# A change to a kernel

A Trainium2 kernel in raw Bass. Each change is traced through the code before it is run; then its result is given, and at the end why.

## The inputs

From the reference program:

~~~python
D_MODEL = 1024
BATCH = 1
SEQ = 512
DEPTH = 2
CHUNK = 64
N_MIXERS = 2
N_MLSTM = (DEPTH + 1) // 2
N_RGLRU = DEPTH // 2
ML_HEADS = 8
ML_QK_DIM = D_MODEL // 2 // ML_HEADS
ML_V_DIM = D_MODEL // ML_HEADS
ML_QK = ML_HEADS * ML_QK_DIM
ML_V = ML_HEADS * ML_V_DIM
ML_IN = 2 * ML_QK + 2 * ML_V + 2 * ML_HEADS
GATE_CAP = 15.0
ML_M_INIT = -1e30
LRU_WIDTH = D_MODEL
LRU_BLOCKS = 4
LRU_BLOCK = LRU_WIDTH // LRU_BLOCKS
CONV_WIDTH = 4
LRU_C = 8.0
_FF_RAW = -(-8 * D_MODEL // 3)
D_FF = -(-_FF_RAW // 256) * 256
EPS = 1e-6
kernel_name = "hybrid_mlstm_rglru_trunk"
~~~

The reference program's inputs, by name, type and shape:

~~~text
x: float32 [1, 512, 1024]
ml_w_in: float32 [1, 1024, 3088]
ml_b_if: float32 [1, 16]
ml_head_norm: float32 [1, 1024]
ml_w_out: float32 [1, 1024, 1024]
lru_w_in: float32 [1, 1024, 2048]
lru_conv_w: float32 [1, 4, 1024]
lru_conv_b: float32 [1, 1024]
lru_w_gate_a: float32 [1, 4, 256, 256]
lru_b_gate_a: float32 [1, 1024]
lru_w_gate_x: float32 [1, 4, 256, 256]
lru_b_gate_x: float32 [1, 1024]
lru_lambda: float32 [1, 1024]
lru_w_out: float32 [1, 1024, 1024]
norm_pre_mix: float32 [2, 1024]
norm_post_mix: float32 [2, 1024]
norm_pre_ffn: float32 [2, 1024]
norm_post_ffn: float32 [2, 1024]
ffn_w_gate: float32 [2, 1024, 2816]
ffn_w_up: float32 [2, 1024, 2816]
ffn_w_down: float32 [2, 2816, 1024]
~~~

## The kernel

This version passes the check below. Parts that the changes do not touch are left out, as marked.

~~~python
from contextlib import ExitStack
import numpy as np
import concourse.bass as bass
import concourse.mybir as mybir
F32 = mybir.dt.float32
F32R = mybir.dt.float32r
ALU = mybir.AluOpType
ACT = mybir.ActivationFunctionType
P = 128
D = 1024
S = 512
KT = D // P
TT = S // P
HALF = S // 2
# ... lines 15 to 21 left out
CONV = 4
FF = 2816
FT = FF // P
# ... lines 25 to 33 left out
N_U = N_DOWN0 + 2 * KT
# ... lines 35 to 41 left out
V_PREMIX, V_POSTMIX, V_PREFFN, V_POSTFFN, V_HEAD, V_CONVW, V_CONVB, V_LAM, V_BA = (
# ... lines 43 to 47 left out
def build(nc, a, out):
    ctx = ExitStack()
    with ctx:
# ... lines 51 to 56 left out
        vt = sb("vt", [P, P])
        vx = sb("vx", [P, KT])
        ident = sb("ident", [P, P])
        ones = sb("ones", [P, P])
# ... lines 61 to 73 left out
        accy = sb("accy", [P, S])
        hsq = sb("hsq", [P, KT, HALF])
        diag = sb("diag", [P, 2, P])
        sil = sb("sil", [P, 2, S])
        prod = sb("prod", [P, 2, S])
        region = free[0]
        acth = sb("acth", [P, FT, S], F32R)
        actl = sb("actl", [P, FT, S], F32R)
# ... lines 82 to 113 left out
        upad = sb("upad", [P, KT, CONV - 1 + S + 1])
# ... lines 115 to 120 left out
        lamc = sb("lamc", [P, 6, KT])
# ... lines 122 to 127 left out
        bank = [ctx.enter_context(nc.psum_tensor(f"bank{i}", [P, 512], F32))[:, :] for i in range(8)]
        M = bank[:4]
        SUM = bank[4:6]
        ROW = bank[6:8]
        def sem(name):
            return ctx.enter_context(nc.semaphore(name))
# ... lines 134 to 152 left out
        ysum = sem("ysum")
        ymean = sem("ymean")
        yroot = sem("yroot")
        ydiag = sem("ydiag")
        yrow = sem("yrow")
# ... lines 158 to 163 stand in the diff
        hdiag = sem("hdiag")
        hrow = sem("hrow")
        xf = sem("xf")
        xh = sem("xh")
        xl_v = sem("xl_v")
        xl = sem("xl")
        row_in = sem("row_in")
        gate_in = sem("gate_in")
        up_in = sem("up_in")
# ... lines 173 to 175 left out
        silu = sem("silu")
        prod_done = sem("prod_done")
        act_h = sem("act_h")
        act_l = sem("act_l")
# ... lines 180 to 207 left out
        upz = sem("upz")
# ... lines 209 to 225 left out
        lam_a = sem("lam_a")
        lam_v = sem("lam_v")
# ... lines 228 to 245 left out
        def item_ready(bd, i):
            n, base = first_block[bd], done_before[bd]
# ... lines 248 to 269 left out
        def gate_ready(layer, b, j, m):
            nu = (N_UP0, N_UP1)[layer]
# ... lines 272 to 278 left out
        def _(sp):
            def load(n, src, c=BC, slot=None, wait=None, landed=None):
                s = n % 2 if slot is None else slot
                if wait is None:
                    wait = n - 1 if n >= 2 else None
                if wait is not None:
# ... lines 285 to 313 left out
            def ffn(layer, nu, nd):
                wg, wu = rows(a["ffn_w_gate"][layer]), rows(a["ffn_w_up"][layer])
                wd = rows(a["ffn_w_down"][layer])
                with sp.Fori(0, FP) as j:
                    load(0, wg[:, :, bass.ds(j * BC, BC)], slot=0, wait=nu + 2 * j - 1)
                    load(1, wu[:, :, bass.ds(j * BC, BC)], slot=1, wait=nu + 2 * j)
                with sp.Fori(0, KT) as m:
                    load(0, wd[:, 0:DKT, bass.ds(m * P, P)], c=P, slot=0, wait=nd + 2 * m - 1)
                    load(1, wd[:, DKT:FT, bass.ds(m * P, P)], c=P, slot=1, wait=nd + 2 * m)
            ffn(0, N_UP0, N_DOWN0)
            for n in range(4):
                load(N_U + n, w_lru[:, :, D + n * BC:D + (n + 1) * BC])
# ... lines 326 to 340 left out
        def _(act):
            def hi(n, c=2048, slot=None, landed=None, used=None):
                s = n % 2 if slot is None else slot
                act.wait_ge(raw_in[s], 16 * (n // 2 + 1) if landed is None else landed)
                if used is None:
                    used = n - 1 if n >= 2 else None
                if used is not None:
                    act.wait_ge(w_used, used)
                act.activation(wh[s][:, 0:c], raw[s][:, 0:c], ACT.Copy).then_inc(hi_done, 1)
            def item(bd, i, bk, m0, nm, t0, nt, acc):
                act.wait_ge(*item_ready(bd, i))
                src = bank[bk][:, 0:nm * nt].rearrange("p (m t) -> p m t", m=nm)
                sq = sqy[:, 0:nm * nt].rearrange("p (m t) -> p m t", m=nm)
                act.activation(y[:, m0, t0:t0 + nt] if nm == 1 else y[:, m0:m0 + nm, t0:t0 + nt],
                               bank[bk][:, 0:nt] if nm == 1 else src, ACT.Copy)
                act.wait_ge(item_acc, acc)
                act.activation(sqy[:, 0:nt] if nm == 1 else sq,
                               bank[bk][:, 0:nt] if nm == 1 else src, ACT.Square).then_inc(item_out, 1)
            def items(bd, which, lst):
# ... lines 360 to 376 stand in the diff
                    act.activation(xsh[:, k, q * HALF:(q + 1) * HALF], y[:, k, q * HALF:(q + 1) * HALF],
                                   ACT.Copy).then_inc(xh, 1)
            def ffn(layer, nu, nd):
# ... lines 380 to 395 stand in the diff
                        hi(0, c, slot=0, landed=16 * ((nd + 2) // 2 + 1 + t) + 32 * i, used=nd + 1 + 2 * t + 4 * i)
                        hi(1, c, slot=1, landed=16 * ((nd + 2) // 2 + 1 + t) + 32 * i, used=nd + 2 + 2 * t + 4 * i)
                        down_item(bd, i, t)
                hi(nd + 14, c)
                hi(nd + 15, c)
# ... lines 401 to 403 left out
                act.activation(y[:, bass.ds(2 * i + t, 1), :].rearrange("p a t -> p (a t)"), bank[t][:, :], ACT.Copy)
                act.wait_ge(item_acc, accs_before[bd] + 1 + 2 * i + t)
                act.activation(sqy[:, :], bank[t][:, :], ACT.Square).then_inc(item_out, 1)
            def boundary(bd, lst, n, g):
# ... lines 408 to 414 stand in the diff
            for j in range(TT):
                act.wait_ge(x_in[j], 16)
                act.activation(y[:, 2 * j:2 * j + 2, :], xin[:, j, :].rearrange("p (a t) -> p a t", a=2),
                               ACT.Square, accum_out=small[:, 16 + j:17 + j]).then_inc(xsum, 1)
            hi(0)
# ... lines 420 to 423 left out
            hi(1)
            xs_hi(0, 1)
            hi(2)
            act.wait_ge(gates_mm, 1)
            act.wait_ge(g_v, 1)
            act.activation(tg[:, :], SUM[0][0:40, :], ACT.Tanh, bias=bif[0:40, 1:2], scale=1.0 / GATE_CAP).then_inc(g_a, 1)
            act.wait_ge(g_a, 1)
            act.activation(ge[0:8, :], tg[32:40, :], ACT.Exp, scale=-GATE_CAP).then_inc(g_a, 1)
            hi(3)
            act.wait_ge(g_v, 2)
            act.activation(gl_[0:8, :], gy[0:8, :], ACT.Ln).then_inc(g_a, 1)
            act.wait_ge(g_a, 3)
            act.activation(gi[0:8, :], gl_[0:8, :], ACT.Exp, scale=-1.0).then_inc(g_a, 1)
            hi(4)
            act.wait_ge(g_v, 5)
            act.activation(gem[0:8, :], gm[0:8, :], ACT.Exp, scale=-2.0).then_inc(g_a, 1)
            for n in range(5, 10):
                hi(n)
            OFF = [0, 512, 1024, 896]
            def decays(t):
# ... lines 444 to 446 left out
                for i in range(TT):
                    act.activation(dec[:, OFF[i]:OFF[i] + P], masked[t % 2][:, i, :], ACT.Exp,
                                   bias=ct[:, i, t:t + 1])
                for i in range(TT - 1):
                    last = act.activation(dec[:, OFF[i] + P:OFF[i] + S - P * i],
                                          SUM[0][:, (i + 1) * P:S], ACT.Exp, bias=ct[:, i, t:t + 1])
                last.then_inc(decs, 1)
            def square_nums(t):
# ... lines 455 to 457 left out
                for j in range(TT):
                    src = ROW[j // 2][:, (j % 2) * (DV + 1):(j % 2) * (DV + 1) + DV]
                    last = act.activation(hsq[:, j, 0:DV], src, ACT.Square, scale=float(DV) ** -0.5,
                                          accum_out=den[:, t % 2, 0, j:j + 1])
                last.then_inc(nsq, 1)
            def out_gate(t):
                act.wait_ge(*in_ready(16 + t))
                act.activation(sigo[:, t, :], SUM[1], ACT.Sigmoid).then_inc(in_a, 1)
# ... lines 466 to 469 left out
            for t in range(HEADS):
# ... lines 471 to 473 left out
                if t in (2, 4, 6):
                    hi(9 + t // 2)
                out_gate(t)
            square_nums(HEADS - 1)
            for t in range(HEADS):
                mix_hi(t)
                if t == HEADS - 3:
                    hi(13)
            items(0, [0, 1], ITEMS_OUT)
            hi(14)
            items(0, [2, 3], ITEMS_OUT)
            hi(15)
            boundary(0, ITEMS_OUT, N_UP0, V_PREFFN)
            ffn(0, N_UP0, N_DOWN0)
            boundary(1, ITEMS_DOWN, N_U, V_PREMIX + KT)
            CW3 = V_CONVW + 3 * KT
            def last_tap(k0, nk, t0, nt, i):
                act.wait_ge(u_out, i + 1)
                for m in range(nk):
                    k = k0 + m
                    last = act.activation(uc[:, k, t0:t0 + nt], upad[:, k, CONV - 1 + t0:CONV - 1 + t0 + nt],
                                          ACT.Identity, scale=vt[:, CW3 + k:CW3 + k + 1],
                                          bias=vt[:, V_CONVB + k:V_CONVB + k + 1])
                last.then_inc(uc_out, 1)
# ... lines 498 to 513 stand in the diff
                last_tap(k, 1, 0, S, k)
            hi(N_GB0)
            for k in (6, 7):
                last_tap(k, 1, 0, S, k)
            hi(N_GA)
# ... lines 519 to 525 left out
            hi(N_GX)
            for m in range(KT):
                act.wait_ge(*ga_ready(m, 0))
                act.activation(y[:, m, :], bank[2 + m % 2][:, :], ACT.Sigmoid,
                               bias=vt[:, V_BA + m:V_BA + m + 1]).then_inc(ga_out, 1)
            hi(N_GB1)
# ... lines 532 to 537 left out
            hi(N_GB1 + 1)
            act.wait_ge(lam_v, 3)
            act.wait_ge(w_used, N_GX + 1)
            act.wait_ge(ga_out, 2 * KT)
            for m in range(KT):
                act.activation(la[:, m, :], y[:, m, :], ACT.Exp, scale=lamc[:, 4, m:m + 1])
                act.activation(lt[:, m, :], y[:, m, :], ACT.Tanh, scale=lamc[:, 5, m:m + 1]).then_inc(ab, 1)
# ... lines 545 to 547 left out
            for g in range(1, 4):
                gelu(g)
                if g == 1:
                    hi(N_GB1 + 2)
                if g == 2:
                    hi(N_RGOUT)
# ... lines 554 to 556 left out
            hi(N_RGOUT + 1)
            items(2, [0, 1], ITEMS_OUT)
            hi(N_RGOUT + 2)
            items(2, [2, 3], ITEMS_OUT)
            hi(N_RGOUT + 3)
# ... lines 562 to 568 left out
        def _(pool):
# ... lines 570 to 574 left out
            def hsqr(p, q):
                root(small[:, 12 + 2 * q:14 + 2 * q], small[:, 8 + 2 * q:10 + 2 * q], 2, hmean, 2 * p + q + 1, hroot)
            def residual(bd, q):
                for k in range(KT):
                    pool.wait_ge(yscaled, 16 * bd + 8 * q + k + 1)
                    t = slice(q * HALF, (q + 1) * HALF)
                    pool.tensor_tensor(h[:, k, t], h[:, k, t], y[:, k, t], ALU.add).then_inc(h_up, 1)
# ... lines 582 to 586 left out
            def xs_lo(p, q):
                for k in range(1, KT, 2):
                    pool.wait_ge(xh, 16 * p + 8 * q + k + 1)
                    t = slice(q * HALF, (q + 1) * HALF)
                    pool.tensor_tensor(xsl[:, k, t], y[:, k, t], xsh[:, k, t].bitcast(F32),
                                       ALU.subtract).then_inc(xl_p, 1)
            def boundary(bd):
                ysq(bd, 0)
                residual(bd, 0)
                ysq(bd, 1)
                hsqr(bd + 1, 0)
                residual(bd, 1)
                hsqr(bd + 1, 1)
            pool.memset(gw[:, :, :], 0.0).then_inc(cz, 1)
            pool.memset(bif[:, :], 0.0).then_inc(cz, 1)
            pool.memset(ident[:, :], 0.0).then_inc(consts, 1)
            pool.memset(ones[:, :], 1.0).then_inc(consts, 1)
            pool.memset(expo[:, :], -0.5).then_inc(consts, 1)
            pool.memset(mask[:, :], 0.0).then_inc(consts, 1)
            pool.memset(sel[:, :, :], 0.0).then_inc(consts, 1)
            pool.memset(v[:, :, :, DV:DV + 1], 1.0).then_inc(consts, 1)
            pool.wait_ge(consts, 6)
            pool.affine_select(out=ident[:, :], in_=ident[:, :], compare_op=ALU.not_equal, fill=1.0, base=0,
                               pattern=[[-1, P]], channel_multiplier=1).then_inc(consts, 1)
            pool.affine_select(out=mask[:, :], in_=mask[:, :], compare_op=ALU.is_ge, fill=NEG, base=0,
                               pattern=[[1, P]], channel_multiplier=-1).then_inc(consts, 1)
            pool.affine_select(out=sel[:, :, :], in_=sel[:, :, :], compare_op=ALU.not_equal, fill=1.0, base=0,
# ... lines 614 to 640 left out
            residual(3, 0)
            ysq(3, 1)
            residual(3, 1)
        @block.vector
        def _(dve):
            def lo(n, c=2048, slot=None, count=None):
                s = n % 2 if slot is None else slot
                dve.wait_ge(hi_done, n + 1 if count is None else count)
                dve.tensor_tensor(wl[s][:, 0:c], raw[s][:, 0:c], wh[s][:, 0:c].bitcast(F32),
                                  ALU.subtract).then_inc(lo_done, 1)
# ... lines 651 to 654 left out
            def mean(dst, src, done):
                dve.tensor_scalar(dst, src, 1.0 / D, EPS, ALU.mult, ALU.add).then_inc(done, 1)
            def to_diag(col, wait, at, done, free, free_at, diag=diag):
                dve.wait_ge(wait, at)
                if free is not None:
# ... lines 660 to 668 stand in the diff
                dve.wait_ge(item_out, items_before[bd] + i + 1)
                for m in range(nm):
                    dve.wait_ge(item_acc, accs_before[bd] + 1 + acc_ops(lst[:i]) + m)
                    dve.tensor_tensor(accy[:, t0:t0 + nt], accy[:, t0:t0 + nt], sqy[:, m * nt:(m + 1) * nt],
                                      ALU.add).then_inc(item_acc, 1)
            def ymeans(bd, q):
                dve.wait_ge(ysum, 2 * bd + q + 1)
                mean(small[:, 2 * q:2 * q + 2], SUM[q][:, 0:2], ymean)
            def scale_y(bd, q, g):
                dve.wait_ge(yrow, 2 * bd + q + 1)
                t = slice(q * HALF, (q + 1) * HALF)
                for k in range(KT):
                    dve.scalar_tensor_tensor(out=y[:, k, t], in0=y[:, k, t], scalar=vt[:, g + k:g + k + 1],
                                             in1=ROW[q][:, 0:HALF], op0=ALU.mult, op1=ALU.mult).then_inc(yscaled, 1)
            def hmeans(bd, q):
                dve.wait_ge(hsum, 2 * bd + q + 1)
                mean(small[:, 8 + 2 * q:10 + 2 * q], SUM[q][:, 4:6], hmean)
            def xs_build(p, q, g):
                dve.wait_ge(hrow, 2 * p + q + 1)
                t = slice(q * HALF, (q + 1) * HALF)
# ... lines 689 to 692 left out
                for k in range(KT):
                    dve.scalar_tensor_tensor(out=y[:, k, t], in0=h[:, k, t], scalar=vt[:, g + k:g + k + 1],
                                             in1=ROW[q][:, HALF:S], op0=ALU.mult, op1=ALU.mult).then_inc(xf, 1)
# ... lines 696 to 698 left out
            def next_input(bd, q, g_post, g_pre, n=None):
                dve.wait_ge(yrow, 2 * bd + q + 1)
                t = slice(q * HALF, (q + 1) * HALF)
                for k in range(KT + 3):
                    if k < KT:
                        dve.scalar_tensor_tensor(out=y[:, k, t], in0=y[:, k, t], scalar=vt[:, g_post + k:g_post + k + 1],
                                                 in1=ROW[q][:, 0:HALF], op0=ALU.mult, op1=ALU.mult).then_inc(yscaled, 1)
                    if k >= 3:
                        i = k - 3
                        dve.wait_ge(xh, 16 * (bd + 1) + 8 * q + i + 1)
# ... lines 709 to 716 stand in the diff
            def boundary(bd, lst, n, g_post, g_pre):
                a_items = [i for i in range(len(lst)) if lst[i][4] == HALF and lst[i][3] == 0]
                b_items = [i for i in range(len(lst)) if lst[i][4] == HALF and lst[i][3] == HALF]
                for i in a_items:
                    accumulate(bd, i, lst)
                ymeans(bd, 0)
                to_diag(4, yroot, 2 * bd + 1, ydiag, hrow, 2 * bd + 2)
                for i in b_items[:-1]:
                    accumulate(bd, i, lst)
                next_input(bd, 0, g_post, g_pre, n)
                accumulate(bd, b_items[-1], lst)
# ... lines 728 to 739 stand in the diff
                def rounded(dst_h, dst_l, src, n):
                    dve.wait_ge(prod_done, n)
# ... lines 742 to 768 stand in the diff
                        dve.wait_ge(*gate_ready(layer, 0, j, m))
                        dve.wait_ge(act_l, base + 2 * j)
                        dve.tensor_tensor(sil[:, m, :], bank[m][:, :], hrow_s[:, :], ALU.mult).then_inc(gate_in, 1)
                    lo(0, slot=0, count=nu + 3 + 2 * j)
                    for m in range(2):
                        n = base + 2 * j + m + 1
                        dve.wait_ge(*gate_ready(layer, 1, j, m))
                        dve.tensor_tensor(prod[:, m, :], bank[2 + m][:, :], hrow_s[:, :], ALU.mult).then_inc(up_in, 1)
                        dve.wait_ge(up_in, n)
                        dve.wait_ge(silu, n)
                        dve.tensor_tensor(prod[:, m, :], sil[:, m, :], prod[:, m, :], ALU.mult).then_inc(prod_done, 1)
                        rounded(acth[:, bass.ds(2 * j + m, 1), :].rearrange("p a t -> p (a t)"),
                                actl[:, bass.ds(2 * j + m, 1), :].rearrange("p a t -> p (a t)"), prod[:, m, :], n)
                    lo(0, slot=1, count=nu + 4 + 2 * j)
                bd = 2 * layer + 1
                clear_acc(bd)
                c = DKT * P
                with dve.Fori(0, 6) as m:
                    lo(0, c, slot=0, count=nd + 3 + 2 * m)
                    lo(0, c, slot=1, count=nd + 4 + 2 * m)
                    dve.wait_ge(item_out, items_before[bd] + 1 + m)
                    dve.wait_ge(item_acc, accs_before[bd] + 1 + m)
                    dve.tensor_tensor(accy[:, :], accy[:, :], sqy[:, :], ALU.add).then_inc(item_acc, 1)
                lo(nd + 14, c)
                lo(nd + 15, c)
# ... lines 794 to 801 left out
            dve.tensor_copy(vt[:, :], bank[0][:, 0:P])
# ... lines 803 to 805 left out
            to_diag(12, hroot, 1, hdiag, None, 0)
            to_diag(14, hroot, 2, hdiag, None, 0, diag=diag_b)
            lo(0)
# ... lines 809 to 814 left out
            dve.tensor_scalar(bif[0:40, 1:2], bif[0:40, 0:1], 1.0 / GATE_CAP, None, ALU.mult).then_inc(g_v, 1)
            def q_out(i):
                dve.wait_ge(*in_ready(i))
                q, m0 = i // 2, 2 * (i % 2)
                dve.tensor_scalar(qT[:, m0:m0 + 2, q * HALF:(q + 1) * HALF],
                                  bank[i][:, :].rearrange("p (m t) -> p m t", m=2), float(DK) ** -0.5, None,
                                  ALU.mult).then_inc(in_v, 1)
# ... lines 822 to 829 left out
            dve.tensor_scalar(gy[0:G, :], ge[0:G, :], 1.0, None, ALU.add).then_inc(g_v, 1)
            dve.memset(gz[0:G, :], 0.0)
            dve.wait_ge(g_v, 2)
            dve.scalar_tensor_tensor(out=gd[0:G, :], in0=gy[0:G, :], scalar=-1.0, in1=ge[0:G, :],
                                     op0=ALU.add, op1=ALU.subtract).then_inc(g_v, 1)
            dve.wait_ge(g_a, 4)
            dve.wait_ge(g_v, 3)
            dve.tensor_tensor(gd[0:G, :], gd[0:G, :], gi[0:G, :], ALU.mult).then_inc(gT, 1)
# ... lines 838 to 840 left out
            dve.tensor_tensor_scan(out=gB[0:G, :], data0=glf[0:G, :], data1=gz[0:G, :], initial=0.0,
                                   op0=ALU.add, op1=ALU.add).then_inc(g_v, 1)
            dve.tensor_tensor_scan(out=gm[0:G, :], data0=glf[0:G, :], data1=gli[0:G, :], initial=NEG,
                                   op0=ALU.add, op1=ALU.max).then_inc(g_v, 1)
# ... lines 845 to 858 left out
            dve.tensor_copy(emt[:, :, :], SUM[1][:, 32:64].rearrange("p (j h) -> p j h", j=TT)).then_inc(gT_out, 1)
# ... lines 860 to 869 left out
            def add_mask(t):
# ... lines 871 to 873 left out
                dve.tensor_tensor(masked[t % 2][:, :, :], SUM[0][:, :].rearrange("p (j l) -> p j l", j=TT),
                                  mask[:, None, :].to_broadcast([P, TT, P]), ALU.add).then_inc(msk, 1)
            def weigh(t):
# ... lines 877 to 882 left out
                dve.tensor_tensor(pt[t % 2][:, 1024:1280], dec[:, 1024:1280], M[2][:, 0:256],
                                  ALU.mult).then_inc(ptd, 1)
            def denominators(t):
# ... lines 886 to 894 left out
                dve.tensor_tensor(d[:, 1, :], d[:, 1, :], d[:, 1, :], ALU.mult).then_inc(den_step, 1)
# ... lines 896 to 898 left out
                dve.scalar_tensor_tensor(out=d[:, 2, :], in0=d[:, 1, :], scalar=EPS, in1=d[:, 0, :],
                                         op0=ALU.mult, op1=ALU.add).then_inc(dens, 1)
            def normalise(t):
# ... lines 902 to 904 left out
                for j in range(TT):
                    src = ROW[j // 2][:, (j % 2) * (DV + 1):(j % 2) * (DV + 1) + DV]
                    last = dve.tensor_scalar(nsc[t % 2][:, j, :], src, den[:, t % 2, 3, j:j + 1], None, ALU.mult)
                last.then_inc(nscd, 1)
            def gate_out(t):
                dve.wait_ge(nT, t + 1)
                dve.wait_ge(in_a, t + 1)
                dve.scalar_tensor_tensor(out=y[:, t, :], in0=M[3][:, :], scalar=vt[:, V_HEAD + t:V_HEAD + t + 1],
                                         in1=sigo[:, t, :], op0=ALU.mult, op1=ALU.mult).then_inc(ym, 1)
            for t in range(HEADS + 2):
# ... lines 915 to 920 left out
                if t in (2, 4, 6):
                    lo(9 + t // 2)
# ... lines 923 to 927 left out
            lo(13)
            clear_acc(0)
            for i in range(4):
                if i % 2:
                    lo(14 + i // 2)
                accumulate(0, i, ITEMS_OUT)
# ... lines 934 to 946 stand in the diff
                if nk == 1:
                    dve.tensor_tensor(upad[:, k0, CONV - 1:CONV - 1 + S], bank[bk][:, :], hrow_s[:, :],
                                      ALU.mult).then_inc(u_out, 1)
                else:
                    dve.tensor_tensor(upad[:, k0:k0 + nk, CONV - 1 + t0:CONV - 1 + t0 + nt],
                                      bank[bk][:, :].rearrange("p (m t) -> p m t", m=2),
                                      hrow_s[:, None, t0:t0 + nt].to_broadcast([P, nk, nt]), ALU.mult).then_inc(u_out, 1)
            def gb_row(g, b0):
                for m in range(2):
                    dve.wait_ge(*gb_ready(g, m))
                    dve.tensor_tensor(gel[:, 2 * g + m, :], bank[b0 + m][:, :], hrow_s[:, :],
                                      ALU.mult).then_inc(gb_in, 1)
            def convolve(k, ready):
                dve.wait_ge(uc_out, ready)
                for j in range(CONV - 1):
                    if j:
                        dve.wait_ge(conv, 3 * k + j)
# ... lines 964 to 973 stand in the diff
                if k == 4:
                    u_in(4, 1, 0, S, 0, 4)
                    u_in(5, 1, 0, S, 1, 5)
                if k == 6:
                    lo(N_GB0)
                    u_in(6, 1, 0, S, 2, 6)
                    u_in(7, 1, 0, S, 3, 7)
                convolve(k, 3 if k < 2 else 4 if k < 4 else k + 1)
            lo(N_GA)
            gb_row(0, 0)
            dve.wait_ge(lam_a, 2)
            dve.reciprocal(lamc[:, 4, :], lamc[:, 2, :])
            dve.scalar_tensor_tensor(out=lamc[:, 5, :], in0=lamc[:, 2, :], scalar=-1.0, in1=lamc[:, 1, :],
                                     op0=ALU.add, op1=ALU.subtract).then_inc(upz, 1)
            dve.wait_ge(upz, 2)
            dve.tensor_tensor(lamc[:, 4, :], lamc[:, 4, :], lamc[:, 5, :], ALU.mult).then_inc(upz, 1)
            dve.wait_ge(upz, 3)
            dve.tensor_tensor(lamc[:, 3, :], lamc[:, 4, :], lamc[:, 3, :], ALU.subtract).then_inc(upz, 1)
            dve.wait_ge(upz, 4)
            dve.scalar_tensor_tensor(out=lamc[:, 2, :], in0=vt[:, V_LAM:V_LAM + KT], scalar=0.0, in1=lamc[:, 3, :],
                                     op0=ALU.min, op1=ALU.add).then_inc(upz, 1)
            dve.wait_ge(upz, 5)
            dve.tensor_scalar(lamc[:, 4, :], lamc[:, 2, :], LRU_C, None, ALU.mult)
            dve.tensor_scalar(lamc[:, 5, :], lamc[:, 2, :], -LRU_C, None, ALU.mult).then_inc(lam_v, 1)
            lo(N_GX)
            for m in range(KT):
                if m == 2:
                    lo(N_GB1)
                dve.wait_ge(ga_out, KT + m + 1)
                dve.wait_ge(ul, m + 1)
                dve.tensor_tensor(uc[:, m, :], uc[:, m, :], sgi[:, m % 2, :], ALU.mult).then_inc(iu, 1)
            lo(N_GB1 + 1)
            gb_row(1, 0)
            for m in range(KT):
                dve.wait_ge(ab, m + 1)
                dve.tensor_tensor(y[:, m, :], la[:, m, :], la[:, m, :], ALU.mult).then_inc(rsq, 1)
                dve.wait_ge(rsq, m + 1)
                dve.scalar_tensor_tensor(out=lt[:, m, :], in0=y[:, m, :], scalar=1.0, in1=lt[:, m, :],
                                         op0=ALU.add, op1=ALU.mult).then_inc(one_a2, 1)
            for m in range(KT):
                dve.wait_ge(roots, m // 4 + 1)
                dve.wait_ge(iu, m + 1)
                dve.tensor_tensor(uc[:, m, :], lt[:, m, :], uc[:, m, :], ALU.mult).then_inc(rsq, 1)
                dve.wait_ge(rsq, KT + 2 * m + 1)
                dve.tensor_tensor_scan(out=y[:, m, :], data0=la[:, m, :], data1=uc[:, m, :], initial=0.0,
                                       op0=ALU.mult, op1=ALU.add).then_inc(rsq, 1)
                dve.wait_ge(rsq, KT + 2 * m + 2)
                dve.wait_ge(gb_out, m + 1)
                dve.tensor_tensor(lt[:, m, :], y[:, m, :], gel[:, m, :], ALU.mult).then_inc(ry, 1)
# ... lines 1023 to 1044 left out
            to_diag(6, yroot, 8, ydiag, yrow, 7)
# ... lines 1046 to 1052 left out
        def _(pe):
# ... lines 1054 to 1057 left out
            def split_block(n, mm, dst, t0, nt, ready=None, between={}):
                s = n % 2
                for k in range(KT):
                    if k in between:
                        between[k]()
                    if ready is not None:
                        ready(k)
                    c = slice(mm * P, (mm + 1) * P)
                    last = products(dst, kview(wh[s])[:, k, c], kview(wl[s])[:, k, c],
                                    xsh[:, k, t0:t0 + nt], xsl[:, k, t0:t0 + nt], k == 0, k == KT - 1)
                return last
            def full_block(n, banks, done, waits=None, ready=None):
                pe.wait_ge(lo_done, n + 1)
                for mm in range(2):
                    if waits is not None:
                        waits(mm)
                    last = split_block(n, mm, banks[mm], 0, S, ready if mm == 0 else None)
                    last.then_inc(w_used if mm else done, 1)
            def sum_y(bd, q, accs):
                pe.wait_ge(item_acc, accs)
                for j in range(2):
                    t = q * HALF + j * P
                    last = pe.matmul(SUM[q][:, j:j + 1], accy[:, t:t + P], ones[:, 0:1], start=(j == 0),
                                     stop=(j == 1), skip_group_check=True)
                last.then_inc(ysum, 1)
            def row_y(bd, q):
                pe.wait_ge(ydiag, 2 * bd + q + 1)
# ... lines 1085 to 1095 stand in the diff
                pe.matmul(ROW[q][:, HALF:S], ones[:, :], diag[:, :, :].rearrange("p a t -> p (a t)"),
                          start=True, stop=True).then_inc(hrow, 1)
            def mix_ready(even, odd):
                return lambda k: pe.wait_ge(odd if k % 2 else even, k // 2 + 1)
            def xs_ready(p, q):
                def ready(k):
                    if p:
                        pe.wait_ge(xl, 16 * (p - 1) + 8 * q + k + 1)
                    elif k % 2 == 0:
                        pe.wait_ge(xl_v, 8 * p + 4 * q + k // 2 + 1)
                    else:
                        pe.wait_ge(xl_p, 8 * p + 4 * q + k // 2 + 1)
                return ready
            def first_two(n, p, done, bd=None):
                dn = done if isinstance(done, tuple) else (done, done)
                for b in range(2):
                    pe.wait_ge(lo_done, n + b + 1)
                    for mm in range(2):
                        between = {}
# ... lines 1115 to 1135 stand in the diff
                sum_y(bd, 1, accs_before[bd] + 1 + acc_ops(lst[:nb]))
            def sum_y_a(bd):
                lst, na, _ = accs_after[bd]
                sum_y(bd, 0, accs_before[bd] + 1 + acc_ops(lst[:na]))
            def out_proj(bd, n, ready):
                base = items_before[bd]
                full_block(n, [M[0], M[1]], item_done, ready=ready)
                full_block(n + 1, [M[2], M[3]], item_done)
                for b in range(2):
                    pe.wait_ge(lo_done, n + 3 + b)
                    pe.wait_ge(item_out, base + b + 1)
                    for mm in range(2):
                        last = split_block(n + 2 + b, mm, M[b][:, mm * HALF:(mm + 1) * HALF], 0, HALF)
                    last.then_inc(item_done, 1)
                for b in range(2):
                    pe.wait_ge(item_out, base + b + 3)
                    for mm in range(2):
                        between = {}
                        if b == 0 and mm == 1:
                            between = {0: lambda: sum_y_a(bd), 5: lambda: row_y(bd, 0)}
                        last = split_block(n + 2 + b, mm, M[2 + b][:, mm * HALF:(mm + 1) * HALF], HALF, HALF,
                                           between=between)
                    last.then_inc(w_used, 1)
            def down_part(s, part, dst, t0, nt, between={}):
                for k in range(DKT):
                    if k in between:
                        between[k]()
                    kk = part * DKT + k
                    last = products(dst, kview(wh[s], P)[:, k, :], kview(wl[s], P)[:, k, :],
                                    acth[:, kk, t0:t0 + nt], actl[:, kk, t0:t0 + nt],
                                    kk == 0, kk == FT - 1)
                return last
            def ffn(layer, nu, nd):
                base = 22 * layer
                bd = 2 * layer + 1
                first_two(nu, bd, (gate_done, up_done), bd - 1)
                with pe.Fori(1, FP) as j:
                    for b, done in ((0, gate_done), (1, up_done)):
                        pe.wait_ge(lo_done, nu + 1 + b + 2 * j)
                        for mm in range(2):
                            if b == 0:
                                pe.wait_ge(gate_in, base + 2 * j - 1 + mm)
                                if mm:
                                    pe.wait_ge(up_in, base + 2 * j - 1)
                            else:
                                pe.wait_ge(up_in, base + 2 * j - 1 + mm)
# ... lines 1182 to 1185 left out
                            last.then_inc(w_used if mm else done, 1)
                pe.wait_ge(gate_in, base + 22)
                pe.wait_ge(act_l, base + 20)
                it = items_before[bd]
                with pe.Fori(0, 3) as i:
                    for t in range(2):
                        pe.wait_ge(item_out, it - 1 + t + 2 * i)
                        for part in range(2):
                            pe.wait_ge(lo_done, nd + 1 + part + 2 * t + 4 * i)
                            if part:
                                pe.wait_ge(act_l, base + 22)
                            down_part(part, part, M[t][:, :], 0, S).then_inc(w_used, 1)
                pe.wait_ge(item_out, it + 5)
                for part in range(2):
                    pe.wait_ge(lo_done, nd + 13 + part)
                    down_part(part, part, M[0][:, :], 0, S).then_inc(w_used, 1)
                pe.wait_ge(item_out, it + 6)
                for part in range(2):
                    pe.wait_ge(lo_done, nd + 15 + part)
                    last = down_part(part, part, M[1][:, 0:HALF], 0, HALF)
                last.then_inc(item_done, 1)
                pe.wait_ge(up_in, base + 22)
                down_part(0, 0, M[2][:, 0:HALF], HALF, HALF,
                          {5: lambda: sum_y_a(bd), 9: lambda: row_y(bd, 0)}).then_inc(w_used, 1)
# ... lines 1210 to 1231 left out
            for b in range(2):
                full_block(N_K + b, [M[2 * b], M[2 * b + 1]], in_done,
                           waits=lambda mm, b=b: pe.wait_ge(in_v, 2 * b + mm + 1))
# ... lines 1235 to 1255 left out
            def scores(t):
                if t:
                    pe.wait_ge(decs, t)
                pe.matmul(SUM[0][:, :], sel[:, t, :], z[:, :], start=True, stop=True).then_inc(mrow, 1)
# ... lines 1260 to 1283 left out
            def out_gate(t):
# ... lines 1285 to 1288 left out
                split_block(N_O + t // 2, t % 2, SUM[1], 0, S).then_inc(w_used if t % 2 else in_done, 1)
# ... lines 1290 to 1303 left out
            for b in range(2):
                full_block(N_U + 2 + b, [M[2 * b], M[2 * b + 1]], u_done,
                           waits=lambda mm, b=b: pe.wait_ge(u_out, 2 * b + mm + 1))
            full_block(N_GB0, [M[0], M[1]], gb_done, waits=lambda mm: pe.wait_ge(u_out, 5 + mm))
# ... lines 1308 to 1320 left out
            for b in range(3):
                def bank_read(mm, b=b):
                    if b == 1:
                        pe.wait_ge(ga_out, 16)
                    else:
                        pe.wait_ge(gb_out, (1 if b == 0 else 3) + mm)
# ... lines 1327 to 1365 left out
~~~

## The check

Each version is built for the chip and then run in the instruction-level simulator with its race detector on. The run must end, and the outputs must be finite and agree with the reference within bounds. A version can fail by a data race, a semaphore race, a deadlock, NaN or inf, wrong values, a read of memory that it has not written, or a refusal by the build. The simulator fills memory that was never written with NaN and refuses most reads of bytes that still belong to an earlier tile. The race detector takes semaphore waits and drains, with what follows from them, as order. Queue order serves between TensorE's matmuls and transposes, except in the row-tile case below; on another engine it does not order a compute instruction's write after an earlier compute instruction's read, whatever the distance. It also counts as data races, when nothing orders them, two engines on one PSUM bank and 32-partition quadrant, reads included; two matmuls from different row tiles of one tiling mode into one bank and quadrant; and two Pool instructions in which different Q7 cores both read or both write the same 16 partitions, the cores being counted from each operand's start partition. A wait on an engine's compute instruction covers its earlier compute instructions. Most reads of SBUF or PSUM bytes last written under another tensor's name are refused, padding included.

## Change 1, to the kernel above

~~~diff
--- before.py
+++ after.py
@@ -158,6 +158,7 @@
         yscaled = sem("yscaled")
         h_up = sem("h_up")
         h_sq = sem("h_sq")
+        h_acc = sem("h_acc")
         hsum = sem("hsum")
         hmean = sem("hmean")
         hroot = sem("hroot")
@@ -360,17 +361,15 @@
                 for i in which:
                     item(bd, i, *lst[i],
                          accs_before[bd] + 1 + acc_ops(lst[:i]))
-            def next_input(bd, q, g, n=None):
+            def next_input(bd, q, g):
                 for k in range(KT):
                     act.wait_ge(h_up, 16 * bd + 8 * q + k + 1)
                     act.activation(xsh[:, k, q * HALF:(q + 1) * HALF], h[:, k, q * HALF:(q + 1) * HALF],
                                    ACT.Copy, scale=vt[:, g + k:g + k + 1]).then_inc(xh, 1)
                     if k == 0 and (q == 1 or bd):
-                        act.wait_ge(hsum, 2 * bd + q)
+                        act.wait_ge(h_acc, 3 * (2 * bd + q))
                     act.activation(hsq[:, k, :], h[:, k, q * HALF:(q + 1) * HALF],
                                    ACT.Square).then_inc(h_sq, 1)
-                    if n is not None and k == 2:
-                        hi(n)
             def xs_hi(p, q):
                 for k in range(KT):
                     act.wait_ge(xf, 16 * p + 8 * q + k + 1)
@@ -380,16 +379,16 @@
                 base = 22 * layer
                 for q in range(2):
                     act.wait_ge(gate_in, base + q + 1)
-                    act.activation(sil[:, :, 0:HALF], sil[:, :, 0:HALF], ACT.Silu).then_inc(silu, 1)
+                    t = slice(q * HALF, (q + 1) * HALF)
+                    act.activation(sil[:, :, t], sil[:, :, t], ACT.Silu).then_inc(silu, 1)
+                    hi(nu + 2 + q)
                 with act.Fori(1, FP) as j:
-                    hi(0, slot=0, landed=16 * (nu // 2 + 1) + 16 * j, used=nu - 1 + 2 * j)
-                    hi(1, slot=1, landed=16 * (nu // 2 + 1) + 16 * j, used=nu + 2 * j)
                     for m in range(2):
                         act.wait_ge(gate_in, base + 2 * j + m + 1)
                         act.activation(sil[:, m, :], sil[:, m, :], ACT.Silu).then_inc(silu, 1)
+                    hi(0, slot=0, landed=16 * (nu // 2 + 2) + 16 * j, used=nu + 1 + 2 * j)
+                    hi(1, slot=1, landed=16 * (nu // 2 + 2) + 16 * j, used=nu + 2 + 2 * j)
                 c = DKT * P
-                hi(nd, c)
-                hi(nd + 1, c)
                 bd = 2 * layer + 1
                 with act.Fori(0, 3) as i:
                     for t in range(2):
@@ -408,7 +407,8 @@
                 a_items = [i for i in range(len(lst)) if lst[i][4] == HALF and lst[i][3] == 0]
                 b_items = [i for i in range(len(lst)) if lst[i][4] == HALF and lst[i][3] == HALF]
                 items(bd, a_items + b_items[:-1], lst)
-                next_input(bd, 0, g, n)
+                hi(n)
+                next_input(bd, 0, g)
                 items(bd, b_items[-1:], lst)
                 hi(n + 1)
                 next_input(bd, 1, g)
@@ -498,16 +498,16 @@
             def u_hi(k):
                 act.wait_ge(conv, 3 * k + 3)
                 act.activation(uch[:, k, :], uc[:, k, :], ACT.Copy).then_inc(uh, 1)
-            act.wait_ge(lam_v, 1)
-            act.activation(lamc[:, 1, :], lamc[:, 0, :], ACT.Exp, scale=-1.0).then_inc(lam_a, 1)
-            act.wait_ge(lam_v, 2)
-            act.activation(lamc[:, 3, :], lamc[:, 2, :], ACT.Ln).then_inc(lam_a, 1)
             last_tap(0, 2, 0, HALF, 0)
             last_tap(2, 2, 0, HALF, 1)
             hi(N_U + 2)
             last_tap(0, 2, HALF, HALF, 2)
             last_tap(2, 2, HALF, HALF, 3)
             hi(N_U + 3)
+            act.wait_ge(lam_v, 1)
+            act.activation(lamc[:, 1, :], lamc[:, 0, :], ACT.Exp, scale=-1.0).then_inc(lam_a, 1)
+            act.wait_ge(lam_v, 2)
+            act.activation(lamc[:, 3, :], lamc[:, 2, :], ACT.Ln).then_inc(lam_a, 1)
             for k in range(4):
                 u_hi(k)
             for k in (4, 5):
@@ -660,9 +660,13 @@
                     dve.wait_ge(free, free_at)
                 dve.tensor_scalar(diag[:, 0, :], ident[:, :], small[:, col:col + 1], None, ALU.mult)
                 dve.tensor_scalar(diag[:, 1, :], ident[:, :], small[:, col + 1:col + 2], None, ALU.mult).then_inc(done, 1)
+            def second_row(bd):
+                hmeans(bd, 1)
+                to_diag(14, hroot, 2 * bd + 4, hdiag, hrow, 2 * bd + 3)
+                row_copy(bd, 1)
             def clear_acc(bd):
                 if bd:
-                    dve.wait_ge(ysum, 2 * bd)
+                    dve.wait_ge(hsum, 2 * bd)
                 dve.memset(accy[:, :], 0.0).then_inc(item_acc, 1)
             def accumulate(bd, i, lst):
                 _, m0, nm, t0, nt = lst[i]
@@ -709,8 +713,17 @@
                         dve.scalar_tensor_tensor(out=xsl[:, i, t], in0=h[:, i, t], scalar=vt[:, g_pre + i:g_pre + i + 1],
                                                  in1=xsh[:, i, t].bitcast(F32), op0=ALU.mult,
                                                  op1=ALU.subtract).then_inc(xl, 1)
-                        if n is not None and i == 2:
+                        if n is not None and i == 0:
                             lo(n)
+            def add_up(bd, q):
+                at = 3 * (2 * bd + q)
+                dve.wait_ge(h_sq, 16 * bd + 8 * q + 8)
+                dve.tensor_tensor(hsq[:, 0:4, :], hsq[:, 0:4, :], hsq[:, 4:8, :], ALU.add).then_inc(h_acc, 1)
+                dve.wait_ge(h_acc, at + 1)
+                dve.tensor_tensor(hsq[:, 0:2, :], hsq[:, 0:2, :], hsq[:, 2:4, :], ALU.add).then_inc(h_acc, 1)
+                dve.wait_ge(h_acc, at + 2)
+                dve.tensor_tensor(accy[:, q * HALF:(q + 1) * HALF], hsq[:, 0, :], hsq[:, 1, :],
+                                  ALU.add).then_inc(h_acc, 1)
             def row_copy(bd, q):
                 dve.wait_ge(hrow, 2 * bd + q + 3)
                 dve.tensor_copy(hrow_s[:, q * HALF:(q + 1) * HALF], ROW[q][:, HALF:S]).then_inc(row_in, 1)
@@ -728,12 +741,12 @@
                 ymeans(bd, 1)
                 lo(n + 1)
                 to_diag(6, yroot, 2 * bd + 2, ydiag, yrow, 2 * bd + 1)
+                add_up(bd, 0)
+                next_input(bd, 1, g_post, g_pre)
                 hmeans(bd, 0)
-                next_input(bd, 1, g_post, g_pre)
+                add_up(bd, 1)
                 to_diag(12, hroot, 2 * bd + 3, hdiag, yrow, 2 * bd + 2)
                 row_copy(bd, 0)
-                hmeans(bd, 1)
-                to_diag(14, hroot, 2 * bd + 4, hdiag, hrow, 2 * bd + 3)
             def ffn(layer, nu, nd):
                 base = 22 * layer
                 row = 4 * layer
@@ -742,27 +755,30 @@
                     dve.tensor_copy(dst_h, src).then_inc(act_h, 1)
                     dve.wait_ge(act_h, n)
                     dve.tensor_tensor(dst_l, src, dst_h.bitcast(F32), ALU.subtract).then_inc(act_l, 1)
-                def half(q):
+                def scaled(q):
                     t = slice(q * HALF, (q + 1) * HALF)
                     gate, up = (bank[2 * q + i][:, :].rearrange("p (m t) -> p m t", m=2) for i in range(2))
                     r = hrow_s[:, None, t].to_broadcast([P, 2, HALF])
-                    n = base + q + 1
                     dve.wait_ge(*gate_ready(layer, 0, 0, q))
                     dve.wait_ge(row_in, row + q + 1)
-                    if layer or q:
-                        dve.wait_ge(act_l, n - 1)
-                    dve.tensor_tensor(sil[:, :, 0:HALF], gate, r, ALU.mult).then_inc(gate_in, 1)
+                    if layer:
+                        dve.wait_ge(act_l, base)
+                    dve.tensor_tensor(sil[:, :, t], gate, r, ALU.mult).then_inc(gate_in, 1)
                     dve.wait_ge(*gate_ready(layer, 1, 0, q))
-                    dve.tensor_tensor(prod[:, :, 0:HALF], up, r, ALU.mult).then_inc(up_in, 1)
+                    dve.tensor_tensor(prod[:, :, t], up, r, ALU.mult).then_inc(up_in, 1)
+                def half(q):
+                    t = slice(q * HALF, (q + 1) * HALF)
+                    n = base + q + 1
                     dve.wait_ge(up_in, n)
                     dve.wait_ge(silu, n)
-                    dve.tensor_tensor(prod[:, :, 0:HALF], sil[:, :, 0:HALF], prod[:, :, 0:HALF],
-                                      ALU.mult).then_inc(prod_done, 1)
-                    rounded(acth[:, 0:2, t], actl[:, 0:2, t], prod[:, :, 0:HALF], n)
+                    dve.tensor_tensor(prod[:, :, t], sil[:, :, t], prod[:, :, t], ALU.mult).then_inc(prod_done, 1)
+                    rounded(acth[:, 0:2, t], actl[:, 0:2, t], prod[:, :, t], n)
+                scaled(0)
+                second_row(2 * layer)
+                lo(nu + 2)
+                scaled(1)
                 half(0)
-                row_copy(2 * layer, 1)
                 half(1)
-                lo(nu + 2)
                 lo(nu + 3)
                 with dve.Fori(1, FP) as j:
                     for m in range(2):
@@ -934,13 +950,6 @@
             boundary(0, ITEMS_OUT, N_UP0, V_POSTMIX, V_PREFFN)
             ffn(0, N_UP0, N_DOWN0)
             boundary(1, ITEMS_DOWN, N_U, V_POSTFFN, V_PREMIX + KT)
-            row_copy(1, 1)
-            dve.scalar_tensor_tensor(out=lamc[:, 0, :], in0=vt[:, V_LAM:V_LAM + KT], scalar=-1.0,
-                                     in1=vt[:, V_LAM:V_LAM + KT], op0=ALU.mult, op1=ALU.max).then_inc(lam_v, 1)
-            dve.wait_ge(lam_a, 1)
-            dve.tensor_scalar(lamc[:, 2, :], lamc[:, 1, :], 1.0, None, ALU.add).then_inc(lam_v, 1)
-            dve.memset(upad[:, :, 0:CONV - 1], 0.0).then_inc(upz, 1)
-            dve.wait_ge(upz, 1)
             def u_in(k0, nk, t0, nt, bk, i):
                 dve.wait_ge(*u_ready(i))
                 dve.wait_ge(row_in, 4)
@@ -964,10 +973,18 @@
                     w = V_CONVW + j * KT + k
                     dve.scalar_tensor_tensor(out=uc[:, k, :], in0=upad[:, k, j:j + S], scalar=vt[:, w:w + 1],
                                              in1=uc[:, k, :], op0=ALU.mult, op1=ALU.add).then_inc(conv, 1)
-            for i in range(4):
-                u_in(2 * (i % 2), 2, HALF * (i // 2), HALF, i, i)
-                if i == 2:
-                    lo(N_U + 2)
+            u_in(0, 2, 0, HALF, 0, 0)
+            u_in(2, 2, 0, HALF, 1, 1)
+            second_row(1)
+            lo(N_U + 2)
+            u_in(0, 2, HALF, HALF, 2, 2)
+            u_in(2, 2, HALF, HALF, 3, 3)
+            dve.scalar_tensor_tensor(out=lamc[:, 0, :], in0=vt[:, V_LAM:V_LAM + KT], scalar=-1.0,
+                                     in1=vt[:, V_LAM:V_LAM + KT], op0=ALU.mult, op1=ALU.max).then_inc(lam_v, 1)
+            dve.wait_ge(lam_a, 1)
+            dve.tensor_scalar(lamc[:, 2, :], lamc[:, 1, :], 1.0, None, ALU.add).then_inc(lam_v, 1)
+            dve.memset(upad[:, :, 0:CONV - 1], 0.0).then_inc(upz, 1)
+            dve.wait_ge(upz, 1)
             for k in range(KT):
                 if k == 2:
                     lo(N_U + 3)
@@ -1085,11 +1102,11 @@
                 pe.matmul(ROW[q][:, 0:HALF], ones[:, :], diag[:, :, :].rearrange("p a t -> p (a t)"),
                           start=True, stop=True).then_inc(yrow, 1)
             def sum_h(bd, q):
-                for k in range(KT):
-                    pe.wait_ge(h_sq, 16 * bd + 8 * q + k + 1)
-                    for j in range(2):
-                        last = pe.matmul(SUM[q][:, 4 + j:5 + j], hsq[:, k, j * P:(j + 1) * P], ones[:, 0:1],
-                                         start=(k == 0 and j == 0), stop=(k == KT - 1), skip_group_check=True)
+                pe.wait_ge(h_acc, 3 * (2 * bd + q) + 3)
+                for j in range(2):
+                    t = q * HALF + j * P
+                    last = pe.matmul(SUM[q][:, 4 + j:5 + j], accy[:, t:t + P], ones[:, 0:1], start=(j == 0),
+                                     stop=(j == 1), skip_group_check=True)
                 last.then_inc(hsum, 1)
             def row_h(p, q, diag=diag):
                 pe.wait_ge(hdiag, 2 * p + q + 1)
@@ -1115,21 +1132,21 @@
                         if bd is not None and b == 0 and mm == 1:
                             between = {0: lambda: sum_y_b(bd)}
                         if bd is not None and b == 1 and mm == 0:
-                            between = {0: lambda: sum_h(bd, 0), 4: lambda: row_y(bd, 1)}
+                            between = {3: lambda: row_y(bd, 1)}
+                        if bd is not None and b == 1 and mm == 1:
+                            between = {4: lambda: sum_h(bd, 0)}
                         last = split_block(n + b, mm, M[b][:, mm * HALF:(mm + 1) * HALF], 0, HALF,
                                            xs_ready(p, 0) if b == 0 and mm == 0 else None, between)
                     last.then_inc(dn[b], 1)
                 for b in range(2):
                     for mm in range(2):
+                        between = {}
+                        if bd is not None:
+                            between = [[{}, {4: lambda: row_h(p, 0)}],
+                                       [{4: lambda: sum_h(bd, 1)}, {6: lambda: row_h(p, 1)}]][b][mm]
                         last = split_block(n + b, mm, M[2 + b][:, mm * HALF:(mm + 1) * HALF], HALF, HALF,
-                                           xs_ready(p, 1) if b == 0 and mm == 0 else None)
+                                           xs_ready(p, 1) if b == 0 and mm == 0 else None, between)
                     last.then_inc(w_used, 1)
-                    if bd is not None:
-                        if b == 0:
-                            row_h(p, 0)
-                            sum_h(bd, 1)
-                        else:
-                            row_h(p, 1)
             accs_after = {0: (ITEMS_OUT, 6, 8), 1: (ITEMS_DOWN, 8, 9), 2: (ITEMS_OUT, 6, 8), 3: (ITEMS_DOWN, 8, 9)}
             def sum_y_b(bd):
                 lst, _, nb = accs_after[bd]
~~~

### Trace

**Step 1. The diff, hunk by hunk.**
- A new semaphore `h_acc`.
- ACT `next_input` loses `n` and its `hi(n)` at k == 2. The guard before writing `hsq` moves from `hsum` to `h_acc >= 3*(2*bd+q)`.
- ACT `ffn`: silu uses halves `t` of `sil`. `hi(nu+2+q)` follows each, and loop hi calls move after the silus with `landed` and `used` shifted by one pair. `hi(nd)` and `hi(nd+1)` go.
- ACT `boundary`: `hi(n)` stands before `next_input(bd, 0, g)`.
- ACT: the `lamc` Exp and Ln move after `hi(N_U + 3)`.
- DVE: new `second_row`; `clear_acc` waits on `hsum`.
- DVE `next_input`: `lo(n)` at i == 0. New `add_up` folds `hsq` into `accy`.
- DVE `boundary`: `add_up(bd,0)`, `next_input(bd,1)`, `hmeans(bd,0)`, `add_up(bd,1)`, `to_diag(12)`, `row_copy(bd,0)`. `hmeans(bd,1)` and `to_diag(14)` leave.
- DVE `ffn`: `half` is split into `scaled` and `half`, with `second_row` between.
- DVE: `lamc`, `upad` clear and `u_in` are reordered around `second_row(1)`.
- PE: `sum_h` reads `accy`; `first_two` gets new `between` points.

**Step 2. hi counts in `ffn`.** Does the loop still name the right blocks? At j = 1, `landed=16*(nu//2+2)+16` is block nu+4 and `used=nu+3` is n-1. At j = 10, slot 0 is block nu+22. FT is 22 and each j takes two blocks, so that is nd, which replaces the removed `hi(nd, c)`. It copies 2048 columns where the load filled DKT*P; the tail of `raw` holds an earlier block, so it was written. DVE's `lo(0, slot=0, count=nu+3+2*j)` at j = 1 wants hi_done nu+5, which is block nu+4. ACT issues that after the silus of j = 1, whose `gate_in` DVE increments before that lo. The counts agree.

**Step 3. The fold of `hsq`.** `add_up(0,0)` waits `h_sq >= 8`, then steps `h_acc` to 1, 2, 3, with a wait before each dependent op. ACT's q = 1 write of `hsq` waits `h_acc >= 3`, so it follows the last read. `accy[:, 0:HALF]` was last read by `sum_y(0,0)`, whose `ysum` DVE has waited on in `ymeans(bd, 0)`. For q = 1, `ymeans(bd, 1)` waits for ysum 2. PE's `sum_h` waits 3*(2*bd+q)+3, the third increment of its own fold. All operands are fp32 SBUF tensors. No unordered access appears here.

**Step 4. SUM banks.** Does `sum_h(bd,0)` write SUM[0] while DVE reads it in `ymeans(bd,0)`? Its `h_acc` wait is on a later DVE instruction, which covers the read. For SUM[1], `ymeans(bd,1)` precedes `add_up(bd,1)` on DVE in the same way. The Trainium skill says a `first_mm` matmul clears bits over the bank and not data, so columns 0:2 are not destroyed.

**Step 5. The new DVE order in `boundary`, against Pool.** `hmeans(bd, 0)` used to stand before `next_input(bd, 1, g_post, g_pre)`; it now stands after. Who consumes `hmean`? Pool's `hsqr(p, q)` calls `root(..., 2, hmean, 2 * p + q + 1, hroot)`. Pool's `boundary` is untouched by the diff:

`ysq(bd, 0)`, `residual(bd, 0)`, `ysq(bd, 1)`, `hsqr(bd + 1, 0)`, `residual(bd, 1)`, `hsqr(bd + 1, 1)`.

So Pool reaches `residual(bd, 1)` only after `hsqr(bd + 1, 0)`. For bd = 0 that call asks for `hmean` at 2*1+0+1 = 3. The two initial means of p = 0 account for 1 and 2, as the first `to_diag(12, hroot, 1, ...)` and `to_diag(14, hroot, 2, ...)` show. The third is `hmeans(0, 0)`.

**Step 6. Does `next_input(0, 1)` on DVE need `residual(0, 1)`?** Run it with q = 1:
- k = 0, 1, 2: `y` is scaled, and `yscaled` goes to 9, 10, 11.
- k = 3: `yscaled` goes to 12, then i = 0 gives `dve.wait_ge(xh, 16 * (bd + 1) + 8 * q + i + 1)`, which is 25.

`xh` has 16 increments from `xs_hi` of p = 0 and 8 from ACT's `next_input(0, 0)`, 24 in all. The 25th is ACT's `next_input(0, 1)` at k = 0, which first does `act.wait_ge(h_up, 16 * bd + 8 * q + k + 1)`, that is `h_up >= 9`. `h_up` is incremented in `residual`; `residual(0, 0)` makes it 8, and the ninth comes from `residual(0, 1)`.

**Step 7. Close the circle.** DVE waits on `xh` 25 inside `next_input(0, 1)`. ACT waits on `h_up` 9. Pool waits on `hmean` 3 inside `hsqr(1, 0)`, ahead of `residual(0, 1)` in its queue. DVE would issue the third `hmean` only after `next_input(0, 1)` returns. Each engine runs its own stream, so none can go around its wait. Could PE break it? PE increments `hsum` after `sum_h(0,0)`, but `hmean` comes only from a DVE `mean`. In the old order `hmeans(bd, 0)` came first, and Pool was free before DVE needed `xh` 25.

The body of `root` is left out. Its arguments name a semaphore, a count and a done semaphore, and it reads `small[:, 8:10]`, which `hmeans(0,0)` writes. If it somehow did not wait, that read would come ahead of the write it needs, which is no pass either.

**Step 8. Is the stall reached?** Before it, DVE needs `yrow` 2 for `next_input(0, 1)`. PE gives that by `row_y(0,1)` at k = 3 of b = 1, mm = 0, after `ydiag` 2 from `to_diag(6)`. That waits `yroot`, which Pool gives in `ysq(0, 1)`, placed before `hsqr`. `lo(n+1)` needs `hi(n+1)`, which ACT issues after the last b item and before `next_input(0, 1)`. `add_up(0, 0)` needs eight `h_sq`, all from q = 0. All of that is available, so the engines arrive at the circle.

**Step 9. Remaining places, briefly.** In `ffn`, `scaled(0)` reads only first-half products from the banks, and `row_h(p,1)` gets its `hdiag` from `second_row` ahead of `scaled(1)`. The ACT silu of q = 0 follows `scaled(0)`, and `lo(nu + 2)` follows its hi. `clear_acc` waiting on `hsum >= 2*bd` orders the memset after `sum_h(bd-1, 1)`, the last reader of `accy`. For `lamc`, ACT and DVE both moved their parts after the first four u blocks, in matching order. No second fault is seen there.

**Step 10. Weighing.** The circle DVE → ACT → Pool → DVE in the first boundary depends on counts alone and so holds on every schedule. No race was found ahead of it. The forecast is that the run stops in `boundary(0, ...)` with DVE on `xh`, ACT on `h_up` and Pool on `hmean`.

Verdict before the run: it deadlocks (chance of passing: 3 in 100).

### Result

The version deadlocked.

~~~text
DeadlockException: Deadlock detected!
simulate(): machine quiescent with 76 timeline(s) still parked — deadlock:
  core 0 I-1305: parked on SemWait { wait: SyncWait { sync_type: semaphore, id: 133, ant_name: Some("hmean"), wait_mode: sem_ge_imm, wait_value: Some(3), wait_reg: None }, receive_overhead_ns: 35 }
  core 0 I-1934: parked on SemWait { wait: SyncWait { sync_type: semaphore, id: 138, ant_name: Some("xh"), wait_mode: sem_ge_imm, wait_value: Some(25), wait_reg: None }, receive_overhead_ns: 7 }
[cut]
~~~

## Trying a fix

Steps 5 to 7 found this circle. I-1305 on `hmean` 3 is Pool's `hsqr(1, 0)`; I-1934 on `xh` 25 is DVE's `next_input(0, 1)`. ACT's `h_up` 9 would be among the cut lines. Moving `residual(bd, 1)` ahead keeps DVE's new order. `u_in` repeats the slip, against step 9: its first calls want `row_in` 4, which `second_row(1)` gives later.

~~~diff
--- before.py
+++ after.py
@@ -595,6 +595,6 @@
                 residual(bd, 0)
                 ysq(bd, 1)
+                residual(bd, 1)
                 hsqr(bd + 1, 0)
-                residual(bd, 1)
                 hsqr(bd + 1, 1)
             pool.memset(gw[:, :, :], 0.0).then_inc(cz, 1)
@@ -953,5 +953,5 @@
             def u_in(k0, nk, t0, nt, bk, i):
                 dve.wait_ge(*u_ready(i))
-                dve.wait_ge(row_in, 4)
+                dve.wait_ge(row_in, 3 if i < 2 else 4)
                 if nk == 1:
                     dve.tensor_tensor(upad[:, k0, CONV - 1:CONV - 1 + S], bank[bk][:, :], hrow_s[:, :],
~~~

Pool's `residual(0, 1)` needs only `yscaled`, so `h_up` 9 and `xh` 25 arrive, DVE reaches `hmeans(0, 0)`, and `hsqr(1, 0)` still precedes `to_diag(12)`'s `hroot` 3. The first two `u_in` calls read only `hrow_s` columns that `row_copy(1, 0)` wrote, which is `row_in` 3; the rest keep 4. The remaining risk is a third fault in code not yet reached, or in left-out lines such as the RG-LRU part and boundary 2. Chance of passing: 80 in 100.

The patched version passed the check.

The run confirms that, with both hunks in, every wait is met and the check passes; neither hunk was run alone, and the patched version was not run on a chip. The patch cures both deadlocks and keeps the change's DVE order; the second deadlock is read from the code, because the failing run stopped ahead of it. It gives up Pool computing `hsqr(bd + 1, 0)` ahead of `residual(bd, 1)`. By the printed code, though not run, the first could also be mended on DVE, with `hmeans(bd, 0)` put before `next_input(bd, 1, g_post, g_pre)`.

## Why change 1 failed

The Trainium skill, on its page "Trainium Architecture — The Big Picture", states that each engine has its own instruction stream and that the engines synchronize only through semaphores. So a wait whose count has not been reached needs an increment that can still be issued. Before the change, `hmeans(bd, 0)` stood ahead of `next_input(bd, 1, g_post, g_pre)`. The second rule is narrower: a wait cannot stand ahead, in one queue, of an increment that its count needs; `row_copy(1, 1)` stood before all `u_in` calls. A chip would hang too.

The trace in hindsight. The forecast was right, by the right cause; steps 5 to 7 decided it. Step 9 is false in "No second fault is seen there": three `row_copy` calls precede the first `u_in`, which waited for a fourth that comes later on the same engine. Step 7 left the body of `root` open; the message settles that a wait on `hmean` for 3 is there. Step 2 took the loop's trip count from `FT`; `FP` is not printed.

To carry over. When a producer is moved later on one engine's queue, list every wait that lies between its old and new place, and follow each through the other engines' queue order back to that producer; do this for each moved producer, even after one circle is found.
